# A change to a kernel

A Trainium2 kernel in raw Bass. Each change is traced through the code before it is run; then its result is given, and at the end why.

## The inputs

From the reference program:

~~~python
D_MODEL = 1024
BATCH = 1
SEQ = 512
DEPTH = 2
CHUNK = 64
D_FF = 2816
SSD_WIDTH = D_MODEL // 2
SSD_HEAD_DIM = 64
SSD_HEADS = SSD_WIDTH // SSD_HEAD_DIM
SSD_GROUPS = 2
SSD_STATE = 64
SSD_CONV = 4
SSD_CONV_DIM = SSD_WIDTH + 2 * SSD_GROUPS * SSD_STATE
HG_WIDTH = D_MODEL - SSD_WIDTH
HG_HEADS = 8
HG_VAL_HEAD = HG_WIDTH // HG_HEADS
HG_KEY_HEAD = 64
HG_KEY_DIM = HG_HEADS * HG_KEY_HEAD
HG_CHUNK = 16
D_MIX = SSD_WIDTH + HG_WIDTH
D_PROJ = SSD_WIDTH + SSD_CONV_DIM + SSD_HEADS + 2 * HG_KEY_DIM + 2 * HG_WIDTH
NORM_EPS = 1e-6
kernel_name = "hymba_ssd_hgrn2_macaron_trunk"
_drawn_inputs = setup_inputs
def setup_inputs(seed: int = 0) -> dict:
    key = jax.random.key(seed)
    ks = jax.random.split(key, 24)
    f32 = jnp.float32
    def nrm(k, shape, fan_in):
        return jax.random.normal(k, shape, f32) * (fan_in ** -0.5)
    def gain(k, shape):
        return 1.0 + 0.05 * jax.random.normal(k, shape, f32)
    u = jax.random.uniform(ks[11], (DEPTH, SSD_HEADS), f32)
    dt0 = jnp.exp(u * (jnp.log(0.1) - jnp.log(0.001)) + jnp.log(0.001))
    dt_bias = dt0 + jnp.log(-jnp.expm1(-dt0))
    return {
        "x": jax.random.normal(ks[0], (BATCH, SEQ, D_MODEL), f32),
        "ffn1_norm": gain(ks[1], (DEPTH, D_MODEL)),
        "ffn1_w_gate": nrm(ks[2], (DEPTH, D_MODEL, D_FF), D_MODEL),
        "ffn1_w_up": nrm(ks[3], (DEPTH, D_MODEL, D_FF), D_MODEL),
        "ffn1_w_down": nrm(ks[4], (DEPTH, D_FF, D_MODEL), D_FF),
        "mix_norm": gain(ks[5], (DEPTH, D_MODEL)),
        "w_in": nrm(ks[6], (DEPTH, D_MODEL, D_PROJ), D_MODEL),
        "ssd_conv_w": nrm(ks[7], (DEPTH, SSD_CONV, SSD_CONV_DIM), SSD_CONV),
        "ssd_conv_b": 0.02 * jax.random.normal(ks[8], (DEPTH, SSD_CONV_DIM), f32),
        "ssd_dt_bias": dt_bias,
        "ssd_a_log": jnp.log(jax.random.uniform(ks[9], (DEPTH, SSD_HEADS), f32, 1.0, 16.0)),
        "ssd_d": gain(ks[10], (DEPTH, SSD_HEADS)),
        "ssd_norm_w": gain(ks[12], (DEPTH, SSD_WIDTH)),
        "hg_lb_logits": 0.5 * jax.random.normal(ks[13], (DEPTH, HG_KEY_DIM), f32),
        "hg_norm_w": gain(ks[14], (DEPTH, HG_VAL_HEAD)),
        "w_out": nrm(ks[15], (DEPTH, D_MIX, D_MODEL), D_MIX),
        "ffn2_norm": gain(ks[16], (DEPTH, D_MODEL)),
        "ffn2_w_gate": nrm(ks[17], (DEPTH, D_MODEL, D_FF), D_MODEL),
        "ffn2_w_up": nrm(ks[18], (DEPTH, D_MODEL, D_FF), D_MODEL),
        "ffn2_w_down": nrm(ks[19], (DEPTH, D_FF, D_MODEL), D_FF),
        "final_norm": gain(ks[20], (D_MODEL,)),
    }
def setup_inputs(seed=0):
    import zlib
    import numpy as np
    out = dict(_drawn_inputs(seed))
    spreads = {}
    factors = {'ssd_conv_b': 2.851}
    for name, (base, spread) in spreads.items():
        noise = np.random.default_rng([zlib.crc32(name.encode()), seed]).standard_normal(out[name].shape)
        drawn = base * np.exp(spread * noise) if base else spread * noise
        out[name] = __import__('jax').numpy.asarray(drawn.astype(out[name].dtype))
    for name, factor in factors.items():
        out[name] = (out[name] * factor).astype(out[name].dtype)
    return out
~~~

## The kernel

This version passes the check below. Parts that the changes do not touch are left out, as marked.

~~~python
import numpy as np
import concourse.bass as bass
from concourse import mybir
from concourse.alu_op_type import AluOpType as ALU
from contextlib import ExitStack
F32 = mybir.dt.float32
F32R = mybir.dt.float32r
I32 = mybir.dt.int32
ACT = mybir.ActivationFunctionType
AX = mybir.AxisListType
P = 128
DEPTH = 2
T = 512
TC = T // P
D = 1024
KD = D // P
# ... lines 17 to 25 left out
EPS = 1e-6
# ... lines 27 to 38 left out
AT = {kp: n for n, kp in enumerate(PROJ)}
# ... lines 40 to 45 left out
for _n, (_kind, _) in enumerate(PROJ):
# ... lines 47 to 49 left out
def mix_row(n, k0=0):
    if n < 0:
        return VALUES_AFTER + 1 + k0 // 2
# ... lines 53 to 59 left out
LAST_BLOCK = {n: MIX0 + i for i, (n, _, _) in enumerate(PBLOCKS)}
# ... lines 61 to 63 left out
CW = WN + 3 * KD
CB = CW + 6 * 4
# ... lines 66 to 69 left out
NEGA = DTB + 8
NIN = NEGA + 8
LB = NIN
OLB = LB + NP
NCOL = OLB + NP
CONV_B, CONV_C = 4, 5
# ... lines 76 to 84 stand in the diff
        self.sem, self.per, self.first = sem, per, before + credit + 1
    def upto(self, l, k):
        return l * self.per + (k + self.first)
class Steps:
    def __init__(self, eng, sem):
        self.eng, self.sem, self.base, self.n = eng, sem, 0, 0
    def did(self, ins):
        ins.then_inc(self.sem, 1)
        self.n += 1
    def settle(self):
        self.eng.wait_ge(self.sem, self.base + self.n)
def trunk_kernel(nc, x_cols, cols, first_norm, logits, lead, up1, dn1, mix, dt_in, up2, dn2, out):
    ctx = ExitStack()
    with ctx:
        def sb(name, shape, dt=F32, at=ctx):
            return at.enter_context(nc.sbuf_tensor(name, shape, dt))
        def ev(name, per=0, before=0, credit=0):
            return Event(ctx.enter_context(nc.semaphore(name)), per, before, credit)
        par = sb("par", [P, NCOL])
        par_all = sb("par_all", [P, DEPTH, NCOL])
        first = sb("first", [P, KD])
        lg = sb("lg", [P, DEPTH, NP])
        lt = sb("lt", [P, 3, NP])
        lp = sb("lp", [P, DEPTH, NP])
        spare = sb("spare", [1, 1])
        rt = sb("rt", [P, TC])
        rh = sb("rh", [P, TC * 8])
        rg = sb("rg", [P, TC])
        headsum = sb("headsum", [P, NP * 8])
        dtw = sb("dtw", [P, KD, 8])
        sel = sb("sel", [P, 8])
        ones = sb("ones", [P, 1])
        pick2 = sb("pick2", [40, 8], F32R)
        ROW = 4 * T
        gap = -((nc.sbuf_base + 31) // 32 * 32) % ROW // 4
        if gap:
            sb("pad", [P, gap])
        assert nc.sbuf_base % ROW == 0, nc.sbuf_base
        hhi = sb("hhi", [P, KD, T], F32R)
        hlo = sb("hlo", [P, KD, T], F32R)
# ... lines 125 to 127 left out
        arena = sb("arena", [P, REGION // 4])
        raw = sb("raw", [P, NS, BW])
        whi = sb("whi", [P, NS, BW], F32R)
        wlo = sb("wlo", [P, NS, BW], F32R)
        x = sb("x", [P, KD, T])
        r = sb("r", [P, T])
        acbs = sb("acbs", [40, T], F32R)
        acc = sb("acc", [P, T])
        sq = sb("sq", [P, T])
# ... lines 137 to 143 stand in the diff
            assert start + kib * 1024 + 4 * int(np.prod(shape[1:])) <= REGION, name
            return nc.alloc_sbuf_tensor_at(name, shape, dt, offset=base + start + int(kib * 1024))
        ahi = place("ahi", [P, NJ, T], 0, F32R)
        alo = place("alo", [P, NJ, T], 44, F32R)
        stage = place("stage", [P, TC, D], 0)
        sq8 = place("sq8", [P, KD, T], 72)
# ... lines 150 to 164 left out
        e1 = [put(f"e1_{i}", [P, T], kib) for i, kib in enumerate((12, 50))]
        e2 = [put(f"e2_{i}", [P, T], kib) for i, kib in enumerate((14, 52))]
        e4 = [put(f"e4_{i}", [P, T], kib) for i, kib in enumerate((16, 54))]
        kdt = put("kdt", [P, TC, P], 20)
        w1 = [put(f"w1_{i}", [P, T], kib) for i, kib in enumerate((18, 56))]
# ... lines 170 to 173 left out
        e3 = [put(f"e3_{i}", [P, T], kib) for i, kib in enumerate((42, 60))]
# ... lines 175 to 197 left out
        ohi = put("ohi", [P, NP, T], 4, F32R)
        olo = [put(f"olo{p}", [P, T], kib, F32R) for p, kib in enumerate((40, 2, 60, 58))]
        eh = u2
        ps = ctx.enter_context(nc.psum_tensor("ps", [P, 8, T], F32))
        def bank(i):
# ... lines 203 to 208 stand in the diff
        loaded = ev("loaded")
        gain_in = ev("gain_in")
        x_in = [ev(f"x_in{m}") for m in range(KD)]
        lead_in = [ev(f"lead_in{q}") for q in range(NS)]
        lead_high = ev("lead_high")
# ... lines 214 to 220 left out
        par_set = ev("par_set", 1)
        lg_max = ev("lg_max")
        lg_exp = ev("lg_exp")
        x_tile = ev("x_tile", 3 * KD, credit=2)
        x_high = ev("x_high", 3 * KD, KD)
# ... lines 226 to 231 stand in the diff
        g_out = ev("g_out", 2 * NJ, credit=2)
        u_out = ev("u_out", 2 * NJ, credit=2)
        silu_g = ev("silu_g", 2 * NJ)
        hid = ev("hid", 2 * NJ)
        hid_high = ev("hid_high", 2 * NJ)
        hid_low = ev("hid_low", 2 * NJ)
        dve_step = ctx.enter_context(nc.semaphore("dve_step"))
# ... lines 239 to 312 left out
        out_turned = ev("out_turned")
# ... lines 314 to 317 left out
        def _(sp):
# ... lines 319 to 323 left out
            with sp.Fori(0, DEPTH) as l:
                def load(w, q, dst, src):
                    sp.wait_ge(split.sem, split.upto(l, w - NS))
                    sp.dma_start(dst, src).then_inc(full[q].sem, 16)
                def ffn(wb, up, dn, i0):
# ... lines 329 to 331 left out
                    for m in range(KD):
                        for s, (j0, j1) in enumerate(DN_PIECES):
# ... lines 334 to 336 left out
                for i, (n, k0, k1) in enumerate(PBLOCKS):
                    w = MIX0 + i
                    if n < 0:
                        load(w, w % NS, raw[:, w % NS, :], mix[l, mix_row(n, k0)])
                    else:
                        load(w, w % NS, raw[:, w % NS, 0:(k1 - k0) * P],
                             mix[l, mix_row(n), :, k0 * P:k1 * P])
# ... lines 344 to 349 left out
                sp.wait_ge(dt_w.sem, dt_w.upto(l, 0))
# ... lines 351 to 358 left out
        def _(pool):
            def made(ins, n):
                ins.then_inc(consts.sem, 1)
                pool.wait_ge(consts.sem, n)
            made(pool.memset(ident[:], 0.0), 1)
            made(pool.affine_select(out=ident[:], in_=ident[:], compare_op=ALU.not_equal, fill=1.0, base=0,
# ... lines 365 to 378 left out
            with pool.Fori(1, DEPTH * W // NS + 1) as i:
# ... lines 380 to 383 left out
        @block.scalar
        def _(act):
            act.dma_start(first[:], first_norm).then_inc(gain_in.sem, 16)
            act.dma_start(par_all[:, :, 0:NIN], cols).then_inc(loaded.sem, 16)
            act.dma_start(lg[:], logits).then_inc(loaded.sem, 16)
            act.dma_start(dtw[:], dt_in[0]).then_inc(dtw_in.sem, 16)
# ... lines 390 to 400 stand in the diff
                q = m % NS
                act.wait_ge(x_in[m].sem, 16)
                act.activation(hhi[:, m, :], x[:, m, :], ACT.Copy, scale=first[:, m:m + 1]).then_inc(x_high.sem, 1)
                if m < NS:
                    act.wait_ge(lead_in[q].sem, 16)
                    act.activation(whi[:, q, 0:LW], raw[:, q, 0:LW], ACT.Copy).then_inc(lead_high.sem, 1)
# ... lines 407 to 410 left out
                if m == NS - 1:
                    act.wait_ge(lg_max.sem, 1)
                    act.activation(lg[:], lg[:], ACT.Exp).then_inc(lg_exp.sem, 1)
                    act.activation(par_all[:, :, NEGA:NEGA + 8], par_all[:, :, NEGA:NEGA + 8], ACT.Exp)\
                       .then_inc(lg_exp.sem, 1)
            with act.Fori(0, DEPTH) as l:
                def hi(w, q=None):
                    q = w % NS if q is None else q
                    act.wait_ge(full[q].sem, 16 * ((w - q) // NS + l * (W // NS)) + 16)
                    act.wait_ge(blk.sem, blk.upto(l, w - NS))
                    act.activation(whi[:, q, :], raw[:, q, :], ACT.Copy).then_inc(high.sem, 1)
                def hi_i(wb, i, q):
                    act.wait_ge(full[q].sem, 16 * (wb // NS + 1) + 16 * i + l * (16 * W // NS))
                    act.wait_ge(blk.sem, blk.upto(l, wb + q - NS) + NS * i)
                    act.activation(whi[:, q, :], raw[:, q, :], ACT.Copy).then_inc(high.sem, 1)
                def ffn(c, wb, k0, gain0):
                    def hidden(i, first):
                        for jj in range(2):
                            k = NJ * c + jj
                            if first:
                                hi_i(wb + NS, i, 2 * jj)
                            act.wait_ge(g_out.sem, g_out.upto(l, k) + 2 * i)
                            act.activation(g2[:, jj, :], g2[:, jj, :], ACT.Silu).then_inc(silu_g.sem, 1)
                            if not first:
                                hi_i(wb + NS, i, 2 * jj)
                            act.wait_ge(hid.sem, hid.upto(l, k) + 2 * i)
                            act.activation(ahi[:, 2 * i + jj, :], u2[:, jj, :], ACT.Copy).then_inc(hid_high.sem, 1)
                            hi_i(wb + NS, i, 2 * jj + 1)
                    hidden(0, True)
                    with act.Fori(1, NJ // 2) as i:
                        hidden(i, False)
                    for m in range(KD):
# ... lines 443 to 449 stand in the diff
                def ready(e, k=0):
                    act.wait_ge(e.sem, e.upto(l, k))
                def do(e, out, in_, f, **kw):
                    act.activation(out, in_, f, **kw).then_inc(e.sem, 1)
                def do_tanh(kind, src):
# ... lines 455 to 459 left out
                def conv_start(t, n):
                    i = {"B": CONV_B, "C": CONV_C}.get(t, t)
                    ready(proj_out, n)
                    do(conv_first, conv_src(t), xr[:, 0:T], ACT.Identity,
                       scale=par[:, CW + 4 * i:CW + 4 * i + 1], bias=par[:, CB + i:CB + i + 1])
# ... lines 465 to 467 left out
                def plain_tanh(kind, p):
                    ready(proj_out, AT[kind, p])
                    do_tanh((kind, p), g2[:, 0, :])
                def hg_exps(p):
                    ready(dist, 2 * p)
                    do(hexp, e2[p % 2][:], e1[p % 2][:], ACT.Exp, scale=-1.0)
                    do(hexp, e1[p % 2][:], e1[p % 2][:], ACT.Exp)
                    do(hexp, e3[p % 2][:], b[:, p, :], ACT.Exp)
                    ready(dist, 2 * p + 1)
                    do(hexp, e4[p % 2][:], e4[p % 2][:], ACT.Exp)
# ... lines 478 to 480 left out
                def values_copy():
                    ready(blk, LAST_BLOCK[-1])
                    for c in range(TC):
                        do(v_tok, vt[:, c, :], bank(4 + c), ACT.Copy, scale=rt[:, c:c + 1])
# ... lines 485 to 493 left out
                def ssd_exps(p):
                    for h in range(2):
# ... lines 496 to 499 left out
                        do(sums_exp, eh[:, h, :], bank(4 + h), ACT.Exp)
                    if p:
                        ready(y_done, p - 1)
                    for h in range(2):
                        k = 2 * p + h
                        for c in range(TC):
                            do(seg, lm[:, h, c * P:(c + 1) * P], in_tiles(bank(4 + h))[:, c, :], ACT.Relu,
                               scale=-1.0, bias=dts[:, 1, c, k:k + 1])
                    for h in range(2):
                        k = 2 * p + h
                        ready(seg, TC * k + TC - 1)
                        do(seg_exp, lm[:, h, :], lm[:, h, :], ACT.Exp, scale=-1.0)
# ... lines 512 to 519 left out
                def gate_log(p):
                    ready(f_gate, p)
                    act.activation(vt[:, p, :], km[:, p, :], ACT.Ln, bias=1.0)
                    do(f_log, b[:, p, :], km[:, p, :], ACT.Ln, scale=par[:, LB + p:LB + p + 1], bias=1.0)
                def gate_inverse(p):
                    ready(f_log, p)
                    do(f_inv, inv[p][:], vt[:, p, :], ACT.Exp, scale=-1.0)
                def chunk_decays():
# ... lines 528 to 530 left out
                    act.activation(dq[:, :, 1:CT], ends(0, CT - 1), ACT.Exp)
                    act.activation(dk[:, :, 0:CT - 1], ends(1, CT), ACT.Exp)
                    act.activation(df[0][:, :, 0:CT // 2 - 1], ends(1, CT // 2), ACT.Exp)
                    act.activation(df[1][:, :, 1:CT // 2], ends(CT // 2, CT - 1), ACT.Exp)
                    act.activation(f2[:, :, 0:CT:4], ends(1, CT, 4), ACT.Exp)
                    do(decay, f2[:, :, 3:CT:4], ends(2, CT, 4), ACT.Exp)
                def keep_up(n):
                    for i, (nn, _, _) in enumerate(PBLOCKS):
                        if nn == n:
                            hi(MIX0 + i + NS)
                for n, (kind, pr) in enumerate(PROJ):
# ... lines 542 to 545 left out
                    if kind == "f":
                        ready(proj_out, n)
                        do(f_exp, km[:, pr, :], g2[:, pr % 2, :], ACT.Exp, scale=-1.0)
# ... lines 549 to 554 left out
                    if n == AT["f", 1]:
                        ready(dt_abs)
                        do(dt_exp, wend[:], wend[:], ACT.Exp)
                    if n in (AT["f", 1], AT["f", 3]):
                        gate_log(pr - 1)
                        if pr == 1:
                            ready(dt_exp)
                            do(dt_log, wend[:], wend[:], ACT.Ln, bias=1.0)
                        gate_log(pr)
                    if n == VALUES_AFTER:
# ... lines 565 to 572 left out
                        do(to_end_exp, wend[:], wend[:], ACT.Exp)
# ... lines 574 to 614 left out
                            ssd_hi(1)
                            ssd_sq(3)
                        hg_hi(pr)
                ssd_hi(2)
                ssd_hi(3)
                for m in range(KD):
# ... lines 621 to 629 stand in the diff
        def _(dve):
            own = Steps(dve, dve_step)
            did, settle = own.did, own.settle
            tt, ts, stt = dve.tensor_tensor, dve.tensor_scalar, dve.scalar_tensor_tensor
            def rsqrt(e, rms, bk, at, n, scale):
                src, minus_half, tmp = (bank(bk)[:, at + i * n:at + i * n + n] for i in range(3))
                did(ts(minus_half, src, -0.5 * scale, -0.5 * EPS, ALU.mult, ALU.add))
                settle()
                did(ts(rms[:].bitcast(I32), minus_half.bitcast(I32), -0.5, MAGIC, ALU.mult, ALU.add))
                for step in range(3):
                    settle()
                    did(tt(tmp, minus_half, rms[:], ALU.mult))
                    settle()
                    did(tt(tmp, tmp, rms[:], ALU.mult))
                    settle()
                    ins = stt(rms[:], tmp, 1.5, rms[:], ALU.add, ALU.mult)
                    if step < 2:
# ... lines 647 to 658 stand in the diff
                stt(hlo[:, m, :], x[:, m, :], gain, hhi[:, m, :].bitcast(F32), ALU.mult, ALU.subtract)\
                    .then_inc(x_low.sem, 1)
            def sum_of_squares(l, k):
                m = k % KD
                dve.wait_ge(x_sq.sem, x_sq.upto(l, k))
                if m == 0:
                    dve.tensor_copy(acc[:], sq[:]).then_inc(x_sum.sem, 1)
                else:
                    dve.wait_ge(x_sum.sem, x_sum.upto(l, k - 1))
                    tt(acc[:], acc[:], sq[:], ALU.add).then_inc(x_sum.sem, 1)
            def norm(l, ph):
                dve.wait_ge(norm_sum.sem, norm_sum.upto(l, ph))
                rsqrt(norm_rms, rt, NORM, 0, TC, 1.0 / D)
            def norm_copy(l, ph):
                dve.wait_ge(norm_spread.sem, norm_spread.upto(l, ph))
                did(dve.tensor_copy(r[:], bank(NORM)))
            for e, n in ((g_out, 2), (u_out, 2), (proj_out, 3), (x_tile, 2), (tanh_used, 2)):
# ... lines 676 to 682 stand in the diff
                settle()
                did(tt(sel[:], sel[:], ident[:, i:i + 8], ALU.add))
            def lead_low(m):
                q, part = m % NS, slice(m // NS * LW, m // NS * LW + LW)
                dve.wait_ge(high.sem if m >= NS else lead_high.sem, q + 1)
                tt(wlo[:, q, part], raw[:, q, part], whi[:, q, part].bitcast(F32), ALU.subtract)\
                    .then_inc(lead_split.sem, 1)
            def first_sum(m):
                dve.wait_ge(x_sq.sem, m + 1)
                if m == 1:
                    tt(acc[:], sq8[:, 0, :], sq8[:, 1, :], ALU.add).then_inc(x_sum.sem, 1)
                elif m:
                    dve.wait_ge(x_sum.sem, m)
                    tt(acc[:], acc[:], sq8[:, m, :], ALU.add).then_inc(x_sum.sem, 1)
            dve.sem_inc(x_sum.sem, 1)
            for m in range(KD):
                low_part(0, m - KD, first[:, m:m + 1])
                lead_low(m)
                if m == 1:
                    dve.wait_ge(loaded.sem, 32)
                    did(tt(lt[:, 0, :], lg[:, 0, :], lg[:, 1, :], ALU.max))
                    settle()
                    tt(lg[:], lg[:], lt[:, 0:1, :].to_broadcast([P, DEPTH, NP]), ALU.subtract)\
# ... lines 706 to 710 left out
            with dve.Fori(0, DEPTH) as l:
                own.base, own.n = l * DVE_STEPS + ahead, 0
                dve.wait_ge(dve_step, own.base)
                dve.wait_ge(x_low.sem, x_low.upto(l, -1))
                dve.wait_ge(lg_exp.sem, 2)
                dve.tensor_copy(par[:, 0:NIN], par_all[:, l, 0:NIN]).then_inc(par_set.sem, 1)
                dve.wait_ge(par_set.sem, par_set.upto(l, 0))
                def ready(e, k=0):
                    dve.wait_ge(e.sem, e.upto(l, k))
                def made(e, ins):
                    ins.then_inc(e.sem, 1)
                def alone():
                    settle()
                    did(dve.memset(spare[:], 0.0))
                def col(c):
                    return par[:, c:c + 1]
                def gate_bounds():
                    did(ts(par[:, CW:SN], par[:, CW:SN], 0.5, None, ALU.mult))
                    did(ts(par[:, NEGA:NEGA + 8], par[:, NEGA:NEGA + 8], -1.0, None, ALU.mult))
                    did(tt(lt[:, 0, :], lg[:, 0, :], lg[:, 1, :], ALU.add))
                    settle()
                    did(dve.reciprocal(lt[:, 1, :], lt[:, 0, :]))
                    settle()
                    did(tt(lp[:], lg[:], lt[:, 1:2, :].to_broadcast([P, DEPTH, NP]), ALU.mult))
                    settle()
                    did(tt(lt[:, 2, :], lp[:, 0, :], lp[:, 1, :], ALU.add))
                    did(tt(par_all[:, 0, LB:LB + NP], lp[:, 0, :], lp[:, 0, :], ALU.subtract))
                    settle()
                    did(tt(par_all[:, 1, LB:LB + NP], lt[:, 2, :], lp[:, 0, :], ALU.subtract))
                    settle()
                    did(dve.tensor_copy(par[:, LB:LB + NP], par_all[:, l, LB:LB + NP]))
                    did(ts(par[:, OLB:OLB + NP], par_all[:, l, LB:LB + NP], -1.0, 1.0, ALU.mult, ALU.add))
                def ffn(c, wb, k0, gain0):
# ... lines 744 to 746 left out
                    with dve.Fori(0, NJ // 2) as i:
                        for jj in range(2):
                            k = NJ * c + jj
                            dve.wait_ge(blk.sem, blk.upto(l, wb + 2 * jj) + NS * i)
                            made(g_out, tt(g2[:, jj, :], bank(jj), r[:], ALU.mult))
                            dve.wait_ge(blk.sem, blk.upto(l, wb + 2 * jj + 1) + NS * i)
                            made(u_out, tt(u2[:, jj, :], bank(2 + jj), r[:], ALU.mult))
                            dve.wait_ge(u_out.sem, u_out.upto(l, k) + 2 * i)
                            dve.wait_ge(silu_g.sem, silu_g.upto(l, k) + 2 * i)
                            made(hid, tt(u2[:, jj, :], g2[:, jj, :], u2[:, jj, :], ALU.mult))
                            dve.wait_ge(hid_high.sem, hid_high.upto(l, k) + 2 * i)
                            made(hid_low, tt(alo[:, 2 * i + jj, :], u2[:, jj, :],
# ... lines 759 to 769 stand in the diff
                settle()
                dve.wait_ge(dtw_in.sem, dtw_in.upto(l, 15))
                made(dt_w, tt(wg[:, :, 0:8], dtw[:], par[:, WN:WN + KD].unsqueeze(2).to_broadcast([P, KD, 8]),
                              ALU.mult))
                norm(l, 1)
                def evac(n):
# ... lines 776 to 778 left out
                    if kind == "f":
                        made(proj_out, tt(g2[:, p % 2, :], src, r[:], ALU.mult))
                    elif kind in ("B", "C", "xs"):
                        made(proj_out, tt(xr[:, 3:T + 3], src, r[:], ALU.mult))
                    else:
# ... lines 784 to 786 left out
                        made(proj_out, stt(g2[:, 0, :], src, 0.5, r[:], ALU.mult, ALU.mult))
                def silu(kind, half, dst, e=None):
                    i = TANHS.index(kind)
                    ready(tanh, i)
                    made(tanh_used, stt(dst, th[:, i % 2, :], 1.0, half, ALU.add, ALU.mult))
                def gate_bound(p):
                    ready(f_exp, p)
                    made(f_gate, ts(km[:, p, :], km[:, p, :], BIG, None, ALU.min))
                def log_gate(p):
                    ready(f_log, p)
                    did(tt(b[:, p, :], b[:, p, :], vt[:, p, :], ALU.subtract))
                    settle()
                    made(f_sum, dve.tensor_tensor_scan(b[:, p, :], keep16[:], b[:, p, :], 0.0,
                                                       ALU.mult, ALU.add))
# ... lines 801 to 807 left out
                def dt_first():
                    ready(dt_tokens)
                    did(tt(dts[:, 0], in_heads(0), rt[:].unsqueeze(2).to_broadcast([P, TC, 8]), ALU.mult))
                    settle()
                    did(tt(dts[:, 0], dts[:, 0], each_tile(par[:, DTB:DTB + 8]), ALU.add))
                    settle()
                    made(dt_abs, stt(wend[:], dts[:, 0], -1.0, dts[:, 0], ALU.mult, ALU.min))
                def dt_rest():
                    ready(dt_log)
                    did(stt(dts[:, 0], dts[:, 0], 0.0, wend[:], ALU.max, ALU.add))
                    settle()
                    made(dt_made, tt(dts[:, 1], dts[:, 0], each_tile(par[:, NEGA:NEGA + 8]), ALU.mult))
                def dt_out():
# ... lines 821 to 823 left out
                    settle()
                    made(dt_tok, tt(ahl[:, :, 32:40], in_heads(1), ahl[:, :, 0:8].bitcast(F32), ALU.subtract))
                def convolve(t):
                    dst = {"B": bf[:], "C": cf[:]}[t] if isinstance(t, str) else xs[:, t % 2, :]
                    i = {"B": CONV_B, "C": CONV_C}.get(t, t)
                    ready(conv_first, CONVS.index(t))
                    for k in range(1, 4):
                        if k > 1:
                            settle()
                        ins = stt(dst, xr[:, k:T + k], col(CW + 4 * i + k), dst, ALU.mult, ALU.add)
                        if k < 3:
                            did(ins)
                        else:
                            made(conv, ins)
                    ready(conv, CONVS.index(t))
                def conv_out(t):
                    dst = {"B": bf[:], "C": cf[:]}[t] if isinstance(t, str) else xs[:, t % 2, :]
                    silu(("cv", t), dst, dst)
# ... lines 842 to 857 left out
                def hg_k(p):
                    ready(hexp, 4 * p)
                    made(key_mul, stt(e2[p % 2][:], km[:, p, :], col(OLB + p), e2[p % 2][:], ALU.mult, ALU.mult))
                    ready(hexp, 4 * p + 3)
                    made(key_mul, stt(e4[p % 2][:], km[:, p, :], col(OLB + p), e4[p % 2][:], ALU.mult, ALU.mult))
                def q_silu(p):
                    ready(proj_out, AT["q", p])
                    silu(("q", p), g2[:, 0, :], g2[:, 1, :])
                def hg_q(p):
                    ready(tanh_used, TANHS.index(("q", p)))
                    ready(hexp, 4 * p + 1)
                    made(query_mul, tt(e1[p % 2][:], g2[:, 1, :], e1[p % 2][:], ALU.mult))
                    ready(hexp, 4 * p + 2)
                    made(query_mul, tt(e3[p % 2][:], g2[:, 1, :], e3[p % 2][:], ALU.mult))
                def hg_tables():
# ... lines 873 to 875 left out
                    def products(dst, decays, firsts):
                        did(dve.tensor_tensor_scan(dst, decays, firsts, 0.0, ALU.mult, ALU.add))
# ... lines 878 to 881 left out
                    settle()
# ... lines 883 to 885 left out
                def times(p, dst, src, table, cs, js, j=CT):
# ... lines 887 to 890 left out
                    made(level, tt(by_chunk(dst, j)[:, cs, js, :], by_chunk(src, j)[:, cs, js, :],
# ... lines 892 to 916 left out
                def hg_states(p):
                    ready(contrib, p)
                    did(dve.tensor_copy(hs[:, 0, :], bank(3)[:, 0:HALF]))
                    for c in range(1, TC - 1):
                        settle()
                        ins = stt(hs[:, c, :], hs[:, c - 1, :], dtile[:, TC * p + c:TC * p + c + 1],
# ... lines 923 to 960 left out
                def ssd_states(p):
# ... lines 962 to 965 left out
                    for c in range(2, TC):
                        for h in range(2):
# ... lines 968 to 970 left out
                            ins = stt(st[gg, c, hh], st[gg, c - 1, hh], eh[gg, h, c * P - P + P - 1:c * P - P + P],
# ... lines 972 to 977 left out
                def ssd_gate(p):
# ... lines 979 to 981 left out
                    did(stt(y2[:, p % 3, :], xs[:, p % 2, :], col(DC + p), bank(7), ALU.mult, ALU.add))
                    settle()
                    made(y_gated, tt(y2[:, p % 3, :], y2[:, p % 3, :], zs[:, p % 2, :], ALU.mult))
                def group_rsqrt(g):
                    ready(group_sum, g)
                    rsqrt(group_norm, rg, 6, GROUP0, TC, 1.0 / (SSD_W // 2))
                def ssd_norm(p):
                    ready(group_spread, p // 2)
                    made(ssd_y, stt(y2[:, p % 3, :], y2[:, p % 3, :], col(SN + p), bank(7), ALU.mult, ALU.mult))
# ... lines 991 to 993 left out
                def hg_norm(p, bk):
                    ready(head_spread, p)
                    made(head_used, stt(b[:, p, :], b[:, p, :], col(HN), bank(bk), ALU.mult, ALU.mult))
# ... lines 997 to 1011 left out
                did(ts(first8[:], keep16[:, 0:2 * NP * TC * CT:2], -1.0, 1.0, ALU.mult, ALU.add))
                did(ts(first4[:], keep16[:, 0:4 * NP * TC * CT // 2:4], -1.0, 1.0, ALU.mult, ALU.add))
                norm_copy(l, 1)
                settle()
                for n, (kind, pr) in enumerate(PROJ):
# ... lines 1017 to 1036 left out
                    if n == AT["q", 0]:
# ... lines 1038 to 1040 left out
                        settle()
# ... lines 1042 to 1062 left out
                    if n == AT["g", 0]:
                        ready(proj_out, n)
                        silu(("g", 0), g2[:, 0, :], gs[:, 0, :])
                        cb_mask()
                    if kind == "xs":
# ... lines 1068 to 1074 left out
                        if pr == 1:
                            ready(head_sum)
                            rsqrt(head_norm, rh, 7, 0, TC * 8, 1.0 / HALF)
# ... lines 1078 to 1084 left out
                    if kind == "z":
# ... lines 1086 to 1089 left out
                        silu(("z", pr), g2[:, 0, :], zs[:, pr % 2, :])
# ... lines 1091 to 1093 left out
                    if n == AT["g", 1]:
                        ssd_states(3)
                        ready(proj_out, n)
                        silu(("g", 1), g2[:, 0, :], gs[:, 1, :])
# ... lines 1098 to 1103 left out
                    if n == AT["g", 2]:
                        ready(proj_out, n)
                        silu(("g", 2), g2[:, 0, :], gs[:, 0, :])
# ... lines 1107 to 1111 left out
                silu(("g", 3), g2[:, 0, :], gs[:, 1, :])
# ... lines 1113 to 1118 left out
                ssd_lo(3)
                for m in range(KD):
                    def mixed(m):
                        ready(blk, OUT0 + m)
                        return stt(x[:, m, :], bank(MIXED[m]), 1.0, x[:, m, :], ALU.mult, ALU.add)
                    residual(l, KD + m, col(WN + KD + m), mixed)
                ffn(1, FFN2, 2 * KD, WN + 2 * KD)
# ... lines 1126 to 1135 stand in the diff
        def _(pe):
            mm = pe.matmul
            pe.wait_ge(consts.sem, 10)
            def products(dst, q, piece, moving, start, stop):
                s = slice(piece * P, piece * P + P)
                mh, ml = moving
                mm(dst, whi[:, q, s], mh, start=start, stop=False)
                mm(dst, whi[:, q, s], ml, start=False, stop=False)
                return mm(dst, wlo[:, q, s], mh, start=False, stop=stop)
            def norm_products(l, ph):
                pe.wait_ge(x_sum.sem, x_sum.upto(l, KD * ph - 1))
                for c in range(TC):
                    last = mm(bank(NORM)[:, c:c + 1], acc[:, c * P:(c + 1) * P], ones[:, 0:1],
                              start=True, stop=True)
                last.then_inc(norm_sum.sem, 1)
            def spread(e, dst, rms):
                for c in range(TC):
                    last = mm(dst[:, c * P:(c + 1) * P], rms[:, c:c + 1].to_broadcast([P, P]), ident[:],
                              start=True, stop=True)
                last.then_inc(e.sem, 1)
            def norm_spreads(l, ph):
                pe.wait_ge(norm_rms.sem, norm_rms.upto(l, ph))
                spread(norm_spread, bank(NORM), rt)
            def h_tile(k):
                return hhi[:, k, :], hlo[:, k, :]
            with pe.Fori(0, DEPTH) as l:
                def ready(e, k=0):
                    pe.wait_ge(e.sem, e.upto(l, k))
                def norm_steps(ph, n, k):
                    if n == 0 and k in (0, KD - 1):
                        ready(x_low, KD * ph - KD + (KD - 2 if k == 0 else KD - 1))
                    if (n, k) == (0, 5):
                        norm_products(l, ph)
                    if (n, k) == (1, 3):
                        norm_spreads(l, ph)
                def ffn(c, wb):
                    ph = 2 * c
                    def begin(i, q):
                        jj, kind = q // 2, q % 2
                        free = (g_out, u_out)[kind]
                        pe.wait_ge(free.sem, free.upto(l, NJ * c + jj - 2) + 2 * i)
                        pe.wait_ge(split.sem, split.upto(l, wb + q) + NS * i)
                    def begin_lead(q):
                        jj, kind = q // 2, q % 2
                        free = (g_out, u_out)[kind]
                        pe.wait_ge(free.sem, free.upto(l, NJ * c + jj - 2))
# ... lines 1182 to 1185 left out
                    def up_staggered():
                        for step in range(KD + NS - 1):
                            for q in range(NS):
                                k = step - q
                                if k == 0:
                                    if c == 0:
                                        begin_lead(q)
                                    else:
                                        begin(0, q)
                                        if q in (1, 2):
                                            ready(x_tile, KD + MIXED.index(3 - q))
                                if c == 0 and k == KD // 2:
                                    ready(split, wb + q)
                                if q == 0 and k < KD:
                                    ready(x_low, KD * ph - KD + k)
# ... lines 1201 to 1204 left out
                            if step == KD - 2:
                                norm_products(l, ph)
# ... lines 1207 to 1217 left out
                    with pe.Fori(0, 2) as i:
                        for mm4 in range(4):
                            pe.wait_ge(x_tile.sem, x_tile.upto(l, KD * ph + mm4 - 2) + 4 * i)
                            for s, (j0, j1) in enumerate(DN_PIECES):
                                w = wb + UP_BLOCKS + 3 * mm4 + s
                                ready(hid_low, NJ * c + j1 - 1)
                                pe.wait_ge(split.sem, split.upto(l, w) + 12 * i)
# ... lines 1225 to 1231 left out
                def values(i, w):
                    q = w % NS
                    for c in range(TC):
                        for kk in range(2):
                            k = 2 * i + kk
                            rows = slice(kk * T, kk * T + T)
                            mm(bank(4 + c), hhi[:, k, cols_of(c)], whi[:, q, rows], start=k == 0, stop=False)
                            mm(bank(4 + c), hlo[:, k, cols_of(c)], whi[:, q, rows], start=False, stop=False)
                            last = mm(bank(4 + c), hhi[:, k, cols_of(c)], wlo[:, q, rows],
                                      start=False, stop=k == KD - 1)
                    last.then_inc(blk.sem, 1)
                def dt_products():
                    ready(dt_w)
                    for k in range(KD):
                        g = 32 * (k % 4)
                        last = mm(bank(7)[g:g + 32, :], wg[:, k, :], x[:, k, :], start=k < 4, stop=k >= 4)
                    last.then_inc(dt_raw.sem, 1)
                def dt_select():
                    ready(dt_copied)
                    for c in range(TC):
                        last = mm(bank(3)[:, c * 8:c * 8 + 8], dtq[:, cols_of(c)], sel[:], start=True, stop=True)
                    last.then_inc(dt_tokens.sem, 1)
                def dt_cumulate():
                    ready(dt_made)
                    mm(bank(3)[:, TC * 8:2 * TC * 8], causal[:], dts[:, 1].rearrange("p c h -> p (c h)"),
                       start=True, stop=True).then_inc(dt_sums.sem, 1)
                def chunk_ends():
                    ready(dt_tok)
                    mm(bank(3)[:, 2 * TC * 8:3 * TC * 8], ident[:, P - 1:P].to_broadcast([P, P]),
                       dts[:, 1].rearrange("p c h -> p (c h)"), start=True, stop=True).then_inc(last_sums.sem, 1)
                def sums_turn():
                    ready(to_end)
                    for c in range(TC):
                        last = mm(bank(3)[0:40, cols_of(c)], ahl[:, c, :].bitcast(F32), ident[:], start=True, stop=True)
                    last.then_inc(acb_turned.sem, 1)
                def b_turn():
                    ready(tanh_used, TANHS.index(("cv", "B")))
                    for c in range(TC):
                        last = pe.transpose(bank(4)[:, cols_of(c)], bf[:, cols_of(c)], ident[:])
                    last.then_inc(b_turned.sem, 1)
                def cb_products():
                    ready(tanh_used, TANHS.index(("cv", "C")))
                    ready(score_masked, 5)
                    for c in range(TC):
                        for g in range(2):
                            gg = slice(HALF * g, HALF * g + HALF)
                            last = mm(bank(5 + g)[:, cols_of(c)], bf[gg, cols_of(c)], cf[gg, cols_of(c)],
# ... lines 1279 to 1373 left out
                def ssd_contribs(p):
# ... lines 1375 to 1380 left out
                    for c in range(TC - 1):
                        last = mm(bank(6)[gg, cols_of(c)], bt[:, c, gg], xde[:, c, :], start=True, stop=True)
                    last.then_inc(s_contrib.sem, 1)
                def ssd_outs(p):
# ... lines 1385 to 1393 left out
                    for c in range(TC):
                        for h in range(2):
                            hh = slice(HALF * h, HALF * h + HALF)
                            mm(bank(7)[hh, cols_of(c)], xdt[:, c, hh], lm[:, h, cols_of(c)],
                               start=c == 0, stop=False, skip_group_check=True)
                    for c in range(1, TC):
                        for h in range(2):
                            hh = slice(HALF * h, HALF * h + HALF)
                            last = mm(bank(7)[hh, cols_of(c)], st[gg, c, hh], cx[gg, h, cols_of(c)],
                                      start=False, stop=c == TC - 1, skip_group_check=True)
                    last.then_inc(y_done.sem, 1)
                def head_sums():
                    ready(o_out, 2 * NP - 1)
                    for c in range(TC):
                        for p in range(NP):
                            last = mm(bank(7)[:, 8 * c:8 * c + 8], km[:, p, cols_of(c)], headsum[:, 8 * p:8 * p + 8],
                                      start=p == 0, stop=p == NP - 1)
                    last.then_inc(head_sum.sem, 1)
                def head_spreads(p, bk):
# ... lines 1413 to 1416 left out
                    for c in range(TC):
                        for h in range(2):
                            k = 8 * c + 2 * p + h
                            last = mm(bank(bk)[HALF * h:HALF * h + HALF, cols_of(c)],
                                      rh[:, k:k + 1].to_broadcast([P, HALF]), ident[:], start=True, stop=True)
                    last.then_inc(head_spread.sem, 1)
                def group_sums(g):
                    ready(y_sq, 2 * g + 1)
                    ready(s_state, 2 * g + 1)
                    for c in range(TC):
                        dst = bank(6)[:, GROUP0 + c:GROUP0 + c + 1]
                        mm(dst, sq[:, cols_of(c)], ones[:, 0:1], start=True, stop=False)
                        last = mm(dst, sqb[:, cols_of(c)], ones[:, 0:1], start=False, stop=True)
# ... lines 1430 to 1434 left out
                for i, (n, k0, k1) in enumerate(PBLOCKS):
                    w = MIX0 + i
                    ready(split, w)
                    if n < 0:
                        values(k0 // 2, w)
                        if k0 == 0:
                            chunk_ends()
                        if k0 == 4:
# ... lines 1443 to 1446 left out
                    if k0 == 0:
                        ready(proj_out, n - 3)
                    for k in range(k0, k1):
# ... lines 1450 to 1456 left out
                        last = products(bank(n % 3), w % NS, k - k0, h_tile(k), k == 0, k == KD - 1)
# ... lines 1458 to 1519 left out
                    out_products(m, LATE).then_inc(blk.sem, 1)
                for m in range(4, KD):
                    ready(split, OUT0 + m)
                    if m < 6:
                        ready(x_tile, KD + m - 4)
# ... lines 1525 to 1543 stand in the diff
    a = {k: np.asarray(v) for k, v in inputs.items()}
    def tile_cols(v):
        return np.moveaxis(v.reshape(*v.shape[:-1], -1, P), -1, -2)
    def k_major(w, j0, n):
        w = w[:, :, j0:j0 + n]
        return w.reshape(w.shape[0], -1, P, n).transpose(0, 2, 1, 3)
# ... lines 1550 to 1552 left out
    def up(gate, up_):
        t = np.stack([col_tiles(gate), col_tiles(up_)], axis=2)
        return np.ascontiguousarray(t.reshape(DEPTH, UP_BLOCKS, P, BW))
    def rows8(v):
        return np.broadcast_to(v[:, None, :], (DEPTH, P, 8))
    following = np.concatenate([a["ffn1_norm"][1:], a["final_norm"][None]])
    cols = np.concatenate([
        tile_cols(a["mix_norm"]), tile_cols(a["ffn2_norm"]), tile_cols(following),
        a["ssd_conv_w"].reshape(DEPTH, 4, 6, P).transpose(0, 3, 2, 1).reshape(DEPTH, P, 24),
# ... lines 1562 to 1571 left out
    blocks = [k_major(w_in, starts[kind] + P * p, P).reshape(DEPTH, P, BW) for kind, p in PROJ]
    values = k_major(w_in, starts["i"], 4 * P)
    blocks[VALUES_AFTER + 1:VALUES_AFTER + 1] = [values[:, :, 2 * i:2 * i + 2].reshape(DEPTH, P, BW) for i in range(VALUES)]
# ... lines 1575 to 1591 left out
~~~

## The check

Each version is built for the chip and then run in the instruction-level simulator with its race detector on. The run must end, and the outputs must be finite and agree with the reference within bounds. A version can fail by a data race, a semaphore race, a deadlock, NaN or inf, wrong values, a read of memory that it has not written, or a refusal by the build. The simulator fills memory that was never written with NaN and refuses most reads of bytes that still belong to an earlier tile.

## Change 1, to the kernel above

~~~diff
--- before.py
+++ after.py
@@ -76,9 +76,10 @@
 LW = BW // 2
 OUT_PIECES = [(half, c) for half in range(2) for c in range(TC)]
 OUT_BANKS = (0, 1, 2, 3, 4, 5, 7, 6)
+OUT_FRONT, OUT_BACK = (1, 2, 5, 7), (3, 4, 6, 8)
 TANHS = ([("q", 0), ("q", 1), ("cv", "B"), ("q", 2), ("cv", "C"), ("q", 3), ("g", 0)]
          + [x for p in range(NP) for x in (("cv", p), ("z", p))] + [("g", 1), ("g", 2), ("g", 3)])
-DVE_STEPS = 152
+DVE_STEPS = 160
 CONVS = ["B", "C", 0, 1, 2, 3]
 class Event:
     def __init__(self, sem, per=0, before=0, credit=0):
@@ -137,7 +138,6 @@
         g2 = sb("g2", [P, 2, T])
         u2 = sb("u2", [P, 2, T])
         ident = sb("ident", [P, P])
-        identr = sb("identr", [P, P], F32R)
         causal = sb("causal", [P, P])
         keep16 = sb("keep16", [P, T])
         def place(name, shape, kib, dt=F32, start=0):
@@ -203,6 +203,8 @@
             return ps[:, i, :]
         def in_tiles(ap):
             return ap.rearrange("p (c t) -> p c t", c=TC)
+        def gain_diag(m):
+            return g2[:].rearrange("p a t -> p (a t)")[:, m * P:m * P + P]
         DOWN, NORM = 4, 6
         MIXED = (4, 5, 1, 2, 4, 5, 7, 6)
         GROUP0 = (TC - 1) * P
@@ -226,6 +228,9 @@
         x_low = ev("x_low", 3 * KD, KD)
         x_sq = ev("x_sq", 3 * KD, KD)
         x_sum = ev("x_sum", 3 * KD, KD)
+        diag = ev("diag", 1)
+        last_log = ev("last_log")
+        last_exp = ev("last_exp")
         norm_sum = ev("norm_sum", 3)
         norm_rms = ev("norm_rms", 3)
         norm_spread = ev("norm_spread", 3)
@@ -390,11 +395,14 @@
             def squares(l, k):
                 act.wait_ge(x_sum.sem, x_sum.upto(l, k - 1))
                 act.activation(sq[:], x[:, k % KD, :], ACT.Square).then_inc(x_sq.sem, 1)
-            def residual(l, k, gain):
+            def residual(l, k, gain, sum_first=False):
                 m = k % KD
                 act.wait_ge(x_tile.sem, x_tile.upto(l, k))
+                if sum_first:
+                    squares(l, k)
                 act.activation(hhi[:, m, :], x[:, m, :], ACT.Copy, scale=gain).then_inc(x_high.sem, 1)
-                squares(l, k)
+                if not sum_first:
+                    squares(l, k)
             act.preload_act_table_set("exp_and_others")
             act.wait_ge(gain_in.sem, 16)
             for m in range(KD):
@@ -443,7 +451,7 @@
                         w = wb + UP_BLOCKS + 3 * m
                         hi(w + NS)
                         hi(w + 1 + NS)
-                        residual(l, k0 + m, par[:, gain0 + m:gain0 + m + 1])
+                        residual(l, k0 + m, par[:, gain0 + m:gain0 + m + 1], c == 1 and m == KD - 1)
                         hi(w + 2 + NS)
                 act.wait_ge(par_set.sem, par_set.upto(l, 0))
                 ffn(0, 0, 0, WN)
@@ -621,9 +629,15 @@
                     hi(OUT0 + m + NS)
                     residual(l, KD + m, par[:, WN + KD + m:WN + KD + m + 1])
                 ffn(1, FFN2, 2 * KD, WN + 2 * KD)
+            act.preload_act_table_set("natural_log_exp_and_others")
+            act.wait_ge(norm_sum.sem, norm_sum.upto(DEPTH, 0))
+            act.activation(rt[:], bank(NORM)[:, 0:TC], ACT.Ln, scale=1.0 / D, bias=first[:, 0:1])\
+               .then_inc(last_log.sem, 1)
+            act.wait_ge(last_log.sem, 1)
+            act.activation(rt[:], rt[:], ACT.Exp, scale=-0.5).then_inc(last_exp.sem, 1)
             act.wait_ge(norm_rms.sem, norm_rms.upto(DEPTH, 0))
             for c in range(TC):
-                act.wait_ge(out_turned.sem, c + 1)
+                act.wait_ge(out_turned.sem, OUT_FRONT[c])
                 act.activation(stage[:, c, 0:T], bank(OUT_BANKS[c]), ACT.Copy,
                                scale=rt[:, c:c + 1]).then_inc(out_act.sem, 1)
         @block.vector
@@ -647,12 +661,13 @@
                         did(ins)
                     else:
                         ins.then_inc(e.sem, 1)
-            def residual(l, k, gain, update):
+            def residual(l, k, gain, update, sum_first=False):
                 update(k % KD).then_inc(x_tile.sem, 1)
-                low_and_sum(l, k, gain)
-            def low_and_sum(l, k, gain):
+                if sum_first:
+                    sum_of_squares(l, k)
                 low_part(l, k, gain)
-                sum_of_squares(l, k)
+                if not sum_first:
+                    sum_of_squares(l, k)
             def low_part(l, k, gain):
                 m = k % KD
                 dve.wait_ge(x_high.sem, x_high.upto(l, k))
@@ -676,7 +691,6 @@
                 for _ in range(n):
                     dve.sem_inc(e.sem, 1)
             dve.wait_ge(consts.sem, 10)
-            did(dve.tensor_copy(identr[:], ident[:]))
             did(tt(pick2[:], ident[0:40, 0:8], ident[0:40, 32:40], ALU.add))
             did(tt(sel[:], ident[:, 0:8], ident[:, 32:40], ALU.add))
             for i in (64, 96):
@@ -759,11 +773,20 @@
                                              ahi[:, 2 * i + jj, :].bitcast(F32), ALU.subtract))
                     if c == 0:
                         gate_bounds()
+                    else:
+                        did(dve.memset(first[:, 0:1], EPS))
+                        settle()
+                        for m in range(KD):
+                            ins = ts(gain_diag(m), ident[:], col(gain0 + m), None, ALU.mult)
+                            if m < KD - 1:
+                                did(ins)
+                            else:
+                                made(diag, ins)
                     for m in range(KD):
                         def down(m):
                             ready(blk, wb + UP_BLOCKS + 3 * m + 2)
                             return stt(x[:, m, :], bank(DOWN + m % 2), 0.5, x[:, m, :], ALU.mult, ALU.add)
-                        residual(l, k0 + m, col(gain0 + m), down)
+                        residual(l, k0 + m, col(gain0 + m), down, c == 1 and m == KD - 1)
                 ffn(0, 0, 0, WN)
                 did(dve.memset(wg[:].rearrange("p k m -> p (k m)"), 0.0))
                 did(dve.memset(ahl[:].bitcast(F32).rearrange("p c m -> p (c m)"), 0.0))
@@ -1126,10 +1149,18 @@
                 assert own.n == DVE_STEPS, own.n
             own.base, own.n = ahead + DEPTH * DVE_STEPS, 0
             dve.wait_ge(norm_sum.sem, norm_sum.upto(DEPTH, 0))
-            rsqrt(norm_rms, rt, NORM, 0, TC, 1.0 / D)
+            minus_half, tmp = (bank(NORM)[:, i * TC:i * TC + TC] for i in (1, 2))
+            did(ts(minus_half, bank(NORM)[:, 0:TC], -0.5 / D, -0.5 * EPS, ALU.mult, ALU.add))
+            dve.wait_ge(last_exp.sem, 1)
+            settle()
+            did(tt(tmp, minus_half, rt[:], ALU.mult))
+            settle()
+            did(tt(tmp, tmp, rt[:], ALU.mult))
+            settle()
+            stt(rt[:], tmp, 1.5, rt[:], ALU.add, ALU.mult).then_inc(norm_rms.sem, 1)
             dve.wait_ge(norm_rms.sem, norm_rms.upto(DEPTH, 0))
             for c in range(TC):
-                dve.wait_ge(out_turned.sem, TC + c + 1)
+                dve.wait_ge(out_turned.sem, OUT_BACK[c])
                 dve.tensor_scalar(stage[:, c, T:2 * T], bank(OUT_BANKS[TC + c]), rt[:, c:c + 1], None,
                                   ALU.mult).then_inc(out_dve.sem, 1)
         @block.tensor
@@ -1525,19 +1556,27 @@
                     out_products(m, SOON)
                     out_products(m, LATE).then_inc(blk.sem, 1)
                 ffn(1, FFN2)
-            for i, (half, c) in enumerate(OUT_PIECES):
-                if i in (0, TC):
-                    pe.wait_ge(x_low.sem, x_low.upto(DEPTH, half * KD // 2 - KD // 2 - 1))
-                if i == TC:
-                    norm_products(DEPTH, 0)
-                if OUT_BANKS[i] == NORM:
-                    pe.wait_ge(norm_rms.sem, norm_rms.upto(DEPTH, 0))
-                for j in range(KD // 2):
-                    m = half * (KD // 2) + j
-                    dst = bank(OUT_BANKS[i])[:, j * P:(j + 1) * P]
-                    mm(dst, hhi[:, m, c * P:(c + 1) * P], identr[:], start=True, stop=False)
-                    last = mm(dst, hlo[:, m, c * P:(c + 1) * P], identr[:], start=False, stop=True)
-                last.then_inc(out_turned.sem, 1)
+            def turn(i, tiles):
+                half, c = OUT_PIECES[i]
+                for m in tiles:
+                    j = m - half * (KD // 2)
+                    last = mm(bank(OUT_BANKS[i])[:, j * P:(j + 1) * P], x[:, m, c * P:(c + 1) * P], gain_diag(m),
+                              start=True, stop=True)
+                return last
+            FRONT, BACK = range(KD // 2), range(KD // 2, KD)
+            pe.wait_ge(diag.sem, diag.upto(DEPTH - 1, 0))
+            pe.wait_ge(x_tile.sem, x_tile.upto(DEPTH - 1, 3 * KD - 2))
+            for c in range(2):
+                turn(c, FRONT).then_inc(out_turned.sem, 1)
+            turn(TC, BACK[:-1])
+            norm_products(DEPTH, 0)
+            turn(TC, BACK[-1:]).then_inc(out_turned.sem, 1)
+            turn(TC + 1, BACK).then_inc(out_turned.sem, 1)
+            turn(2, FRONT).then_inc(out_turned.sem, 1)
+            turn(TC + 2, BACK).then_inc(out_turned.sem, 1)
+            turn(3, FRONT).then_inc(out_turned.sem, 1)
+            pe.wait_ge(norm_rms.sem, norm_rms.upto(DEPTH, 0))
+            turn(TC + 3, BACK).then_inc(out_turned.sem, 1)
 def kernel(**inputs):
     import concourse.bacc as bacc
     from concourse.bass_utils import run_bass_kernel_spmd
~~~

### Trace

1. Hunks in order.
- Constants: `OUT_FRONT`, `OUT_BACK`; `DVE_STEPS` 152 to 160.
- `identr` is removed.
- `gain_diag(m)` views `g2` as eight [128,128] pieces.
- New semaphores `diag` (per 1), `last_log`, `last_exp`.
- ACT `residual` gains `sum_first`, used for c == 1, m == 7.
- ACT tail: table preload, Ln of `bank(NORM)` into `rt`, Exp in place, waits from `OUT_FRONT`.
- DVE `residual` gains `sum_first`; the `identr` copy goes.
- DVE `ffn(1)`: memset of `first[:, 0:1]`, eight diagonal products into `g2`.
- DVE tail: one Newton step replaces `rsqrt`; waits from `OUT_BACK`.
- PE tail: `x` times `gain_diag`, in a new piece order.

2. Step count. `ffn(1)` runs once per trip and adds one `did` for the memset and seven for m = 0..6; m = 7 uses `made(diag, ...)`. 8 + 152 = 160. `residual` uses no `did`. The dropped `identr` copy lies before the loop and changes only the initial count; the line that sets `ahead` is left out. The count agrees with the assertion.

3. Does `gain_diag` overwrite a live `g2`? It spans 8 × 128 = 1024 floats, all of `g2[P,2,512]`. The last trip's `hid` product reads `g2[:, 1]`. ACT's `ahi` copy waits for `hid`, and DVE waits for `hid_high` before the last `hid_low`, so that read is finished. The Silu is covered by `silu_g`. In trip l = 0 nobody on PE reads the diagonals; in l = 1 the next writer of `g2` is DVE itself, which by then has waited for `x_sum` increments of its own sums issued after the diagonals. After l = 1 nothing printed rewrites `g2`.

4. Gains: `col(gain0 + m)` with gain0 = `WN + 2 * KD` selects `following`, which is `final_norm` at l = 1. `gate_bounds` scales only from `CW` on. For fp32 operands, `mm(dst, x[:, m, c*P..], gain_diag(m))` gives x transposed times the diagonal: token rows and gained channels. `diag.upto(1, 0)` = 1 + 0 + 1 = 2, met by the second trip only. DVE completes the seven earlier products before the one carrying the increment.

5. `sum_first` at k = 23: can it deadlock? ACT waits for `x_tile` 23, then `squares` waits for sum 22, then increments `x_sq`. DVE has done sum 22, updates x, waits for `x_sq` 23, sums, and then waits for `x_high` 23, which ACT issues next. No cycle. `sq` is rewritten only after sum 22 has read it.

6. PE reads of x. `x_tile.upto(1, 22)` = 24 + 22 + 3 = 49, with a starting credit of 2: 47 real updates, so all but tile 7 of the last phase. `turn(0)`, `turn(1)` read tiles 0..3 and `turn(TC, BACK[:-1])` reads 4..6. Tile 7 is first read after `norm_products(DEPTH, 0)`, which waits for `x_sum.upto(2, -1)` = 48 + 8 = 56. The sum of k = 23 at l = 1 is 24 + 23 + 9 = 56, hence tile 7 exists.

7. Output banks. The order is 0, 1, 4, 5, 2, 7, 3, 6. Tile 6's down result was in bank 4 and tile 7's in bank 5. Bank 4 is written after tile 6's update has read it; DVE may then be reading bank 5, a different one. Bank 5 is written after sum 56. Bank 6 waits for `norm_rms`. Columns of one bank are separate, complete groups.

8. `out_turned`: front pieces finish at 1, 2, 5, 7 and back pieces at 3, 4, 6, 8. Both tuples match. `stage` overlays the start of `ahi`; both writers wait for `norm_rms`, after all down products.

9. `first[:, 0:1]`: the old gain was read at the start, before the loop; the new EPS is settled before the residual sums that feed `norm_sum`. ACT's Ln therefore reads EPS. `rt` is written by Ln, waited for through `last_log`, then Exp, then `last_exp`. The value is (ss/D + EPS)^-0.5, and the Newton step computes rt(1.5 - 0.5·v·rt²). Numerically right.

10. Who touches the NORM bank at the tail? PE's last `norm_products` matmul raises `norm_sum`. ACT: `act.wait_ge(norm_sum.sem, norm_sum.upto(DEPTH, 0))`, then `act.activation(rt[:], bank(NORM)[:, 0:TC], ACT.Ln, ...)`. DVE: the same `norm_sum` wait, then `did(ts(minus_half, bank(NORM)[:, 0:TC], ...))`, which reads columns 0..3 and writes columns 4..7 of the same bank. Is there an order between the two? `dve.wait_ge(last_exp.sem, 1)` stands after that `ts`, and ACT waits for nothing from DVE between `norm_sum` and the Ln. Both instructions are released by one increment, so they start nearly together.

11. Do disjoint columns excuse it? Ln reads 0..3 and the DVE write goes to 4..7, so no byte is both written and read. The Trainium skill (PSUM page) says that ScalarE and VectorE accesses to one bank in the same 32-partition quadrant collide even with reads on both sides or at disjoint columns, giving an error and wrong reads. Here all 128 partitions of bank 6 are touched by both. In the old tail ACT did not read NORM at all, so this pair is new. Later DVE products on the bank are behind `last_exp` and safe.

12. The removed `identr` leaves no printed reader, and space shrinks by 512 bytes per partition. Counts, banks for the turned pieces, and values hold. The one unordered pair is ACT's Ln read against DVE's first `ts` on bank 6, released by the same semaphore on every schedule. The forecast is a reported PSUM bank conflict; the remaining doubt is whether the detector counts accesses with disjoint written bytes.

Verdict before the run: it fails with a data race (chance of passing: 36 in 100).

### Result

The version failed with a data race.

~~~text
PsumBankConflict: PSUM bank conflict (core 0): Activation READ(ps) and the earlier DVE WRITE(ps) both use PSUM bank 6, partitions 0-31, and nothing orders them: the earlier instruction is DVE instruction #1208 and engine Activation is only synchronized with DVE instructions through #1206.
Prior Instruction I-4010 : DVE TensorScalarPtr wait:S[norm_sum]>=7 out=[dt.float32@ps_set+3076:[[4096, 128], [1, 4]]] in=[dt.float32@ps_set+3072:[[4096, 128], [1, 4]], -0.00048828125, -0.0000005] op0=AluOpType.mult reverse0=False op1=AluOpType.add reverse1=False apply_transpose=False is_tensor_scalar_addr=False is_scalar_tensor_tensor=False is_tensor_tensor_scan=False negate_second_output=False  update:S[dve_step]++1
Current Instruction I-2348 : ACT Activation wait:S[norm_sum]>=7 out=[dt.float32@rt_set:[[4, 128], [1, 4]]] in=[dt.float32@ps_set+3072:[[4096, 128], [1, 4]], dt.float32@first_set:[[8, 128], [1, 1]], 0.0009765625, 0] func=ActivationFunctionType.Ln  update:S[last_log]++1
~~~

## Trying a fix

Steps 10 and 11 found this fault: DVE #1208 (I-4010) is the `ts` writing `minus_half`, I-2348 is the Ln, and both hold only `norm_sum` >= 7 on bank 6. A wait for `last_log` before the `ts` orders them and leaves Exp free to overlap.

~~~diff
--- before.py
+++ after.py
@@ -1151,4 +1151,5 @@
             dve.wait_ge(norm_sum.sem, norm_sum.upto(DEPTH, 0))
             minus_half, tmp = (bank(NORM)[:, i * TC:i * TC + TC] for i in (1, 2))
+            dve.wait_ge(last_log.sem, 1)
             did(ts(minus_half, bank(NORM)[:, 0:TC], -0.5 / D, -0.5 * EPS, ALU.mult, ALU.add))
             dve.wait_ge(last_exp.sem, 1)
~~~

Ln raises `last_log` on completion, so the DVE `ts` touches bank 6 only after ACT's read. Exp touches only `rt`, so it may run beside the `ts`. ACT waits for no DVE event between `norm_sum` and `last_log`, so no cycle arises, and neither `DVE_STEPS` nor space changes. The remaining risk is a later fault that this report hid, in the turned pieces or the left-out output stores. Chance of passing: 88 in 100.

The patched version passed the check.

The run confirms that the one wait removes the report and that no second fault stood behind it in the simulator; the patched version was not run on a chip. The patch cures the fault. It gives up only the overlap of the first `ts` with Ln and keeps the rest of the change. Moving `dve.wait_ge(last_exp.sem, 1)` above the `ts` would also order the pair, but would put the `ts` behind Exp as well.

## Why change 1 failed

The deciding rule, in the Trainium skill's PSUM page, is that two engines may not use one bank and quadrant at once, whatever the columns. Before the change the tail's reads and writes of the norm bank by DVE had no ACT partner: ACT waited for `norm_rms` and read only the output banks. On a chip, when the accesses overlap, the skill reports `PSUM_COLLISION` and mostly wrong data for colliding reads; a write that collides only with a read landed intact.

The trace in hindsight. Steps 10 and 11 decided it and hold. The wait value 7 in the message is 2 × 3 + 1. The recounts of steps 2, 4, 6, 7 and 8 hold as well: 160 steps, `diag` 2, `x_tile` 49, `x_sum` 56, and the `out_turned` counts. Step 2 leaves the line that sets `ahead` unseen. The doubt in step 12 about disjoint bytes is settled: the detector objects. The patched version keeps the order of pieces, the diagonals in `g2` and the single Newton step, and these drew no objection in the simulator.

To carry over. When a change gives a second engine a read or a write of a PSUM bank, check that every access by the other engine to that bank and quadrant, read or write and at any column, is ordered with it by a wait, or a chain of waits, that stands before the later of the two. A semaphore that releases both engines does not order them with each other.
